# A change to a kernel

A Trainium2 kernel in Tile for eight cores. Each change is traced through the code before it is run; then its result is given, and at the end why.

## The inputs

From the reference program:

~~~python
D_MODEL = 1024
BATCH = 1
SEQ = 1024
DEPTH = 2
N_A = DEPTH // 2
N_B = DEPTH - N_A
HEAD_DIM = 64
N_HEADS = D_MODEL // HEAD_DIM
N_META = 16
BLOCK = 128
PAD = BLOCK - N_META
D_DECAY_LORA = max(32, int(round(1.8 * D_MODEL ** 0.5 / 32)) * 32)
D_AAA_LORA = max(32, int(round(1.8 * D_MODEL ** 0.5 / 32)) * 32)
D_MV_LORA = max(32, int(round(1.3 * D_MODEL ** 0.5 / 32)) * 32)
D_GATE_LORA = max(32, int(round(0.6 * D_MODEL ** 0.8 / 32)) * 32)
D_FF = int(math.ceil(8 * D_MODEL / 3 / 256)) * 256
CONV_WIDTH = 3
GN_EPS = 64e-5
RMS_EPS = 1e-6
kernel_name = "yoco_rwkv7_stickbreaking_hybrid"
~~~

The reference program's inputs, by name, type and shape, before any split over the cores:

~~~text
x: bfloat16 [1, 1024, 1024]
meta_tokens: bfloat16 [16, 1024]
norm_mix_g: bfloat16 [2, 1024]
norm_ffn_g: bfloat16 [2, 1024]
ffn_up: bfloat16 [2, 1024, 5632]
ffn_conv_w: bfloat16 [2, 3, 5632]
ffn_conv_b: bfloat16 [2, 5632]
ffn_down: bfloat16 [2, 2816, 1024]
rw_mix: bfloat16 [1, 6, 1024]
rw_wr: bfloat16 [1, 1024, 1024]
rw_wk: bfloat16 [1, 1024, 1024]
rw_wv: bfloat16 [1, 1024, 1024]
rw_wo: bfloat16 [1, 1024, 1024]
rw_w0: bfloat16 [1, 1024]
rw_w1: bfloat16 [1, 1024, 64]
rw_w2: bfloat16 [1, 64, 1024]
rw_a0: bfloat16 [1, 1024]
rw_a1: bfloat16 [1, 1024, 64]
rw_a2: bfloat16 [1, 64, 1024]
rw_g1: bfloat16 [1, 1024, 160]
rw_g2: bfloat16 [1, 160, 1024]
rw_kk: bfloat16 [1, 1024]
rw_ka: bfloat16 [1, 1024]
rw_rk: bfloat16 [1, 16, 64]
rw_lnx_g: bfloat16 [1, 1024]
rw_lnx_b: bfloat16 [1, 1024]
rw_v0: bfloat16 [0, 1024]
rw_v1: bfloat16 [0, 1024, 32]
rw_v2: bfloat16 [0, 32, 1024]
kv_norm_g: bfloat16 [1024]
sb_wk: bfloat16 [1024, 1024]
sb_wv: bfloat16 [1024, 1024]
sb_wq: bfloat16 [1, 1024, 1024]
sb_wo: bfloat16 [1, 1024, 1024]
final_norm_g: bfloat16 [1024]
~~~

## The kernel

This version passes the check below. Parts that the changes do not touch are left out, as marked.

~~~python
from contextlib import ExitStack
import numpy as np
import concourse.bass as bass
from concourse import mybir
from concourse.kernels.custom_comms.mesh import tile_mesh_alltoall_device
from concourse.libnrt import PhysicalAddress, get_dma_mask_from_physical, logical_to_physical_core_id
AF = mybir.ActivationFunctionType
OP = mybir.AluOpType
BF = mybir.dt.bfloat16
HF = mybir.dt.float16
F32 = mybir.dt.float32
G8 = [list(range(8))]
L, D, NM, T, NC_ = 1040, 1024, 16, 130, 8
E0 = T + 4
E1 = T + 2
FF, F2 = 2816, 5632
C = 64
NCH = 17
LP = NCH * C
NPAIR = 9
LN2 = float(np.log(2.0))
GN_EPS, RMS_EPS = 64e-5, 1e-6
def input_shard_spec():
    ax = ("core_a", "core_b", "hbm")
    return {
        "rw_kk": (None, ax),
        "rw_ka": (None, ax),
        "rw_rk": (None, ax, None),
        "rw_lnx_g": (None, ax),
        "rw_lnx_b": (None, ax),
    }
# ... lines 32 to 35 left out
    ident = (p == c).astype(np.float32)
# ... lines 37 to 50 left out
def kernel(tc, ins, outs):
    nc = tc.nc
    V, A, P, PE = nc.vector, nc.scalar, nc.gpsimd, nc.tensor
# ... lines 54 to 56 left out
    def evac(out, in_):
        flip[0] ^= 1
        if flip[0]:
            A.copy(out, in_)
        else:
            V.tensor_copy(out, in_)
# ... lines 63 to 66 left out
    with cpool as cp, wpool as wp:
        def slab_rows(w2d, k0, n=4, gate=None, gate_fn=None):
            t = wp.tile([128, 4, 1024], BF, name="slab", tag="slab")
            if gate is not None:
                (gate_fn or P.tensor_copy)(t[0:1, 0, 0:1], gate)
            nc.sync.dma_start(out=t[:, 0:n, :], in_=w2d[k0 * 128:(k0 + n) * 128, :].rearrange("(k p) n -> p k n", p=128))
            return t
        def slab_cols(w2d, c0, gate=None):
            t = wp.tile([128, 8, 512], BF, name="slabc", tag="slab")
            if gate is not None:
                P.tensor_copy(t[0:1, 0, 0:1], gate)
            nc.sync.dma_start(out=t[:], in_=w2d[:, c0:c0 + 512].rearrange("(k p) n -> p k n", p=128))
            return t
        def two(w2d, gate=None, gate_fn=None):
            return [slab_rows(w2d, 0, gate=gate, gate_fn=gate_fn), slab_rows(w2d, 4)]
        def ksl(slabs, kt, m):
            return slabs[kt // 4][:, kt % 4, m * 128:(m + 1) * 128]
        cst = cp.tile([128, cnp.shape[1]], HF, name="cst")
        A.dma_start(out=cst[:, 0:128], in_=cdram[:, 0:128])
        A.preload_act_table_set("natural_log_exp_and_others")
        def cc(name):
            o, n = coff[name]
            return cst[:, o:o + n]
        ident = cc("ident")
        identb = cp.tile([128, 128], BF, name="identb")
        V.tensor_copy(identb[:], ident)
        ones = cp.tile([128, 128], BF, name="ones")
        V.memset(ones[:], 1.0)
        mb = cp.tile([128, E0], BF, name="mb")
        V.memset(mb[:], 1.0)
        V.memset(mb[:, 0:2], 0.0)
        epsr = cp.tile([128, 1], F32, name="epsr")
        V.memset(epsr[:], RMS_EPS)
        epsg = cp.tile([128, 1], F32, name="epsg")
        V.memset(epsg[:], GN_EPS)
        bkk = cp.tile([128, 1], F32, name="bkk")
        V.memset(bkk[:], 10.0 * LN2)
        H = cp.tile([128, 8, E0], F32, name="H")
        VT = cp.tile([128, 112], F32, name="VT")
        CV = [cp.tile([128, 4, 44], F32, name=f"CV{i}") for i in range(2)]
        YG = cp.tile([128, 4 + LP], HF, name="YG")
# ... lines 108 to 110 left out
        rcv = {}
        for nme in "kvrg":
            rcv[nme] = rp.tile([128, LP], HF, name=f"r_{nme}")
            P.memset(rcv[nme][:, L:LP], 0.0)
        rwa = rp.tile([128, 2, LP], HF, name="r_wa")
# ... lines 116 to 118 left out
        AR = p1.tile([128, 2, LP], BF, name="AR")
        ARc = AR[:].rearrange("p a (c s) -> p a c s", s=C)
        PP = p1.tile([128, NCH, C + 1], F32, name="PP")
        aF = p1.tile([128, NCH, C], HF, name="aF")
        bt = p1.tile([128, NCH, C], BF, name="bt")
        kt = p1.tile([128, NCH, C], BF, name="kt")
        bh = p1.tile([128, NCH, C], HF, name="bh")
        kh = p1.tile([128, NCH, C], HF, name="kh")
        bvb = p1.tile([128, LP], HF, name="bvb")
        SS = p1.tile([128, NCH + 1, C], HF, name="SS")
# ... lines 129 to 133 left out
        ET = mybir.EngineType
        with tc.sbuf_pool(name="p0", bufs=1) as sp, tc.psum_pool(name="q0", bufs=8) as pp, tc.manual_schedule(engines={ET.PE, ET.Activation, ET.DVE, ET.SP}):
            def bank(dt=F32):
                return pp.tile([128, 512 if dt is F32 else 1024], dt, name="bk", tag="bk")
            xa = sp.tile([128, 1024], BF, name="xa")
            xm = sp.tile([22, 1024], BF, name="xm")
            offx = nc.s_assert_within(pid * T - 20 * s1, 0, 890, skip_runtime_bounds_check_because="core 0 starts at 0, core 7 at 890")
            xin = ins["x"][0]
            vA = sp.tile([64, 128], BF, name="vA")
            vB = p1.tile([32, 128], BF, name="vB")
            vC = sp.tile([5, 128], BF, name="vC")
# ... lines 145 to 149 left out
            w1t = sp.tile([128, 8, 64], BF, name="w1t")
            a1t = sp.tile([128, 8, 64], BF, name="a1t")
            g1t = sp.tile([128, 8, 160], BF, name="g1t")
            w2t = sp.tile([65, 1024], BF, name="w2t")
            a2t = sp.tile([65, 1024], BF, name="a2t")
# ... lines 155 to 160 left out
            def vec(t, nm, r0, n):
                nc.sync.dma_start(out=t[r0:r0 + n, :], in_=ins[nm][:].flatten().rearrange("(r p) -> r p", p=128))
# ... lines 163 to 175 left out
            vt = sp.tile([128, 64], F32, name="vt")
            vtb = sp.tile([128, 64], BF, name="vtb")
# ... lines 178 to 180 left out
            sq = sp.tile([128, 1024], BF, name="sq")
            ss = sp.tile([128, 2], F32, name="ss")
            V.memset(ss[:], 1.0)
            A.activation(sq[:], xa[:], AF.Square, accum_out=ss[:, 0:1])
            nm_ = sp.tile([22, 1024], HF, name="nm_")
            V.scalar_tensor_tensor(nm_[:], xm[:], 1.0, xm[:], OP.mult, OP.mult, accum_out=ss[0:22, 1:2])
            rs = sp.tile([128, 2], F32, name="rs")
            A.activation(rs[:], ss[:], AF.Ln, scale=1.0 / D, bias=epsr[:])
            A.activation(rs[:], rs[:], AF.Exp, scale=-0.5)
            na = sp.tile([128, 1024], HF, name="na")
            V.tensor_scalar(na[:], xa[:], rs[:, 0:1], None, OP.mult)
            V.tensor_scalar(nm_[:], xm[:], rs[0:22, 1:2], None, OP.mult)
            def vb(i, n, k=8):
                return vtb[:, i:i + k].unsqueeze(2).to_broadcast([128, k, n])
            xpn = sp.tile([128, 8, 154], HF, name="xpn")
            V.memset(xpn[:, :, 0:4], 0.0)
            b2 = bank(HF)
            for k in range(8):
                PE.transpose(b2[:, k * 22:(k + 1) * 22], nm_[:, k * 128:(k + 1) * 128], ident[0:22, 0:22])
            for q in range(2):
                b = bank(HF)
                for k in range(4 * q, 4 * q + 4):
                    PE.transpose(b[:, (k % 4) * 128:(k % 4 + 1) * 128], na[:, k * 128:(k + 1) * 128], ident)
                if q == 0:
                    V.tensor_tensor(xpn[:, 0:4, 20:148], b[:, 0:512].rearrange("p (k t) -> p k t", k=4), vb(0, 128, 4), OP.mult)
# ... lines 206 to 212 left out
            xpr = sp.tile([128, 8, 154], BF, name="xpr")
# ... lines 214 to 218 left out
            for k in range(8):
                PE.transpose(br[:, k * 22:(k + 1) * 22], xm[:, k * 128:(k + 1) * 128], identb[0:22, 0:22])
            A.copy(xpr[:, :, 20:148], b[:].rearrange("p (k t) -> p k t", k=8))
            r2v = br[:, 0:176].rearrange("p (k t) -> p k t", k=8)
            A.copy(xpr[:, :, 148:154], r2v[:, :, 0:6])
            A.copy(xpr[:, :, 4:20], r2v[:, :, 6:22])
            P.tensor_copy(H[:], xpr[:, :, bass.ds(off, E0)])
            ng = sp.tile([128, 8, T], HF, name="ng")
            dx = sp.tile([128, 8, T], HF, name="dx")
            V.tensor_copy(ng[:], xpn[:, :, bass.ds(off + 4, T)])
            V.tensor_tensor(dx[:], xpn[:, :, bass.ds(off + 3, T)], ng[:], OP.subtract)
            def mix_tile():
                return sp.tile([128, 8, T], HF, name="mx", tag="mx", bufs=4)
            def mixed_v(i):
                m = mix_tile()
                for k in range(8):
                    V.scalar_tensor_tensor(m[:, k, :], dx[:, k, :], vt[:, 16 + 8 * i + k:17 + 8 * i + k], ng[:, k, :], OP.mult, OP.add)
                return m
            def mixed_a(i):
                m = mix_tile()
                for k in range(8):
                    A.activation(m[:, k, :], dx[:, k, :], AF.Copy, scale=vt[:, 16 + 8 * i + k:17 + 8 * i + k])
                V.tensor_tensor(m[:], m[:], ng[:], OP.add)
                return m
            def mixed_p(i):
                m = mix_tile()
                P.tensor_tensor(m[:], dx[:], vb(16 + 8 * i, T), OP.mult)
                P.tensor_tensor(m[:], m[:], ng[:], OP.add)
                return m
            sndt = [wp.tile([128, 4096], HF, name="slabh", tag="slab") for _ in range(2)]
            snd = {}
            swa = sndt[0][:, 0:16 * T].rearrange("p (a k t) -> p a k t", k=8, a=2)
            for i, nme in enumerate("krvg"):
                o = 16 * T if i == 0 else (i - 1) * 8 * T
                snd[nme] = sndt[1 if i else 0][:, o:o + 8 * T].rearrange("p (k t) -> p k t", k=8)
            def a2a(nme):
                tile_mesh_alltoall_device(tc, by8(rcv[nme]), snd[nme], replica_groups=G8)
            xr = mixed_p(0)
            xw = mixed_v(1)
# ... lines 258 to 264 left out
            tw = sp.tile([65, T], HF, name="tw")
            ta = sp.tile([65, T], HF, name="ta")
            V.memset(tw[64:65, :], 1.0)
            V.memset(ta[64:65, :], 1.0)
            A.activation(tw[0:64, :], b[0:64, 0:T], AF.Tanh)
            A.copy(ta[0:64, :], b2[0:64, 0:T])
            xk = mixed_v(2)
            for ia, (nme, w2, tt, sc) in enumerate((("w", w2t, tw, -0.5 * float(np.exp(-0.5))), ("a", a2t, ta, -0.5))):
                tmp = sp.tile([128, 8, T], F32, name="tmp", bufs=2)
                for g in range(3):
                    m0, n = 3 * g, min(3, 8 - 3 * g)
                    b = bank()
                    for j in range(n):
                        PE.matmul(b[:, j * T:(j + 1) * T], w2[:, (m0 + j) * 128:(m0 + j + 1) * 128], tt[:], start=True, stop=True)
                    A.activation(tmp[:, m0:m0 + n, :], b[:, 0:n * T].rearrange("p (m t) -> p m t", m=n), AF.Tanh, scale=0.5)
                V.tensor_scalar(swa[:, ia], tmp[:], sc, sc, OP.mult, OP.add)
            tile_mesh_alltoall_device(tc, rwa[:, :, 0:L].rearrange("p a (r t) -> p a r t", r=8), swa, "R P a S F -> S P a R F", replica_groups=G8)
            xg = mixed_a(5)
            def proj(dst, slabs, src, g0=0, g1=3):
                for g in range(g0, g1):
                    m0, n = 3 * g, min(3, 8 - 3 * g)
                    b = bank()
                    for j in range(n):
                        for k in range(8):
                            PE.matmul(b[:, j * T:(j + 1) * T], ksl(slabs, k, m0 + j), src[:, k, :], start=(k == 0), stop=(k == 7))
                    A.copy(dst[:, m0:m0 + n, :], b[:, 0:n * T].rearrange("p (m t) -> p m t", m=n))
            proj(snd["k"], wk, xk)
            a2a("k")
            xv = mixed_v(3)
            b = bank(BF)
# ... lines 295 to 303 left out
            gs = wp.tile([128, 4096], BF, name="slabg", tag="slab")
            g2a, g2b = gs[:, 0:1024], gs[0:32, 1024:2048]
            cvr = gs[0:88, 2048:2560].rearrange("p (l a t) -> p l a t", l=2, a=2)
            tg1 = p1.tile([128, T], HF, name="tg1")
            tg2 = p1.tile([32, T], HF, name="tg2")
            A.activation(tg1[:], b[:, 0:T], AF.Tanh, scale=0.5)
            A.activation(tg2[:], b2[0:32, 0:T], AF.Tanh, scale=0.5)
            wv = [slab_rows(ins["rw_wv"][0], 0, gate=tg2[0:1, 0:1], gate_fn=A.copy)]
            V.tensor_scalar(tg1[:], tg1[:], 0.5, 0.5, OP.mult, OP.add)
            V.tensor_scalar(tg2[:], tg2[:], 0.5, 0.5, OP.mult, OP.add)
            A.preload_act_table_set("natural_log_exp_and_others")
            proj(snd["r"], wr, xr, 0, 2)
            ksq = bt
            A.activation(fl(ksq), rcv["k"][:], AF.Square, scale=kkv)
            proj(snd["r"], wr, xr, 2, 3)
            a2a("r")
            wv.append(slab_rows(ins["rw_wv"][0], 4, gate=snd["r"][0:1, 7, 0:1], gate_fn=A.copy))
            nc.sync.dma_start(out=g2a, in_=ins["rw_g2"][0, 0:128, :])
            nc.sync.dma_start(out=g2b, in_=ins["rw_g2"][0, 128:160, :])
            for nm, r0, n in (("norm_ffn_g", 0, 16), ("kv_norm_g", 16, 8), ("final_norm_g", 24, 8)):
                vec(vB, nm, r0, n)
            for l in range(2):
                nc.sync.dma_start(out=cvr[:, l, 0, :], in_=ins["ffn_conv_w"][l, 0:2, :].flatten().rearrange("(r p) -> r p", p=128))
                nc.sync.dma_start(out=cvr[0:44, l, 1, :], in_=ins["ffn_conv_w"][l, 2, :].rearrange("(r p) -> r p", p=128))
                nc.sync.dma_start(out=cvr[44:88, l, 1, :], in_=ins["ffn_conv_b"][l, :].rearrange("(r p) -> r p", p=128))
            cum = wp.tile([128, 2048], F32, name="slabf", tag="slab")[:, 0:LP]
            Pinv = wp.tile([128, 2048], F32, name="slabf", tag="slab")[:, 0:LP].rearrange("p (c s) -> p c s", s=C)
            rn = wp.tile([128, 2048], F32, name="slabf", tag="slab")[:, 0:LP]
            hb = wp.tile([128, 4096], HF, name="slabh", tag="slab")
# ... lines 333 to 339 left out
            k2 = wp.tile([128, 4096], HF, name="slabh", tag="slab")[:, 0:LP].rearrange("p (c s) -> p c s", s=C)
            k2f = k2.rearrange("p c s -> p (c s)")
            kam = sp.tile([128, 2], F32, name="kam")
# ... lines 343 to 346 left out
            V.memset(k2[:, L // C, L % C:], 0.0)
            V.tensor_tensor(by8(k2f), by8(rcv["k"]), by8(fl(t1)), OP.mult)
            for o, n in pieces:
                b = bank()
                PE.matmul(b[:, 0:n], cc("bones"), fl(ksq)[:, o:o + n], start=True, stop=True)
                V.tensor_scalar(rn[:, o:o + n], b[:, 0:n], 1e-24, float(2.0 ** 20), OP.max, OP.mult)
            for sl in (slice(0, 512), slice(512, LP)):
                A.activation(rn[:, sl], rn[:, sl], AF.Ln)
                A.activation(rn[:, sl], rn[:, sl], AF.Exp, scale=-0.5, bias=bkk[:])
            def keys1(lo, hi):
                V.scalar_tensor_tensor(kknf[:, lo:hi], rcv["k"][:, lo:hi], kkv, rn[:, lo:hi], OP.mult, OP.mult)
                hl = min(hi, L)
                V.tensor_tensor(nbf[:, lo:hl], kknf[:, lo:hl], rwa[:, 1, lo:hl], OP.mult)
            def keys2(lo, hi):
                c0, c1 = lo // C, hi // C
                V.tensor_tensor(aF[:, c0:c1], kkn[:, c0:c1], PP[:, c0:c1, 0:C], OP.mult)
                A.copy(ARc[:, 0, c0:c1], aF[:, c0:c1])
                V.tensor_tensor(bt[:, c0:c1], nb[:, c0:c1], Pinv[:, c0:c1], OP.mult)
                V.tensor_tensor(kt[:, c0:c1], k2[:, c0:c1], Pinv[:, c0:c1], OP.mult)
            def keys3(lo, hi):
                c0, c1 = lo // C, hi // C
                V.tensor_tensor(ARc[:, 1, c0:c1], rv["r"][:, c0:c1], PP[:, c0:c1, 1:C + 1], OP.mult)
            def keys4(lo, hi):
                c0, c1 = lo // C, hi // C
                V.tensor_tensor(bh[:, c0:c1], nb[:, c0:c1], Ph[:, c0:c1], OP.mult)
                V.tensor_tensor(kh[:, c0:c1], k2[:, c0:c1], Ph[:, c0:c1], OP.mult)
# ... lines 373 to 377 left out
            for kh_ in range(2):
                for g in range(3):
                    m0, n = 3 * g, min(3, 8 - 3 * g)
                    for j in range(n):
                        for k in range(4 * kh_, 4 * kh_ + 4):
                            PE.matmul(bvs[g][:, j * T:(j + 1) * T], ksl(wv, k, m0 + j), xv[:, k, :], start=(k == 0 and j == 0), stop=(k == 7), skip_group_check=True)
                    if kh_:
                        A.copy(snd["v"][:, m0:m0 + n, :], bvs[g][:, 0:n * T].rearrange("p (m t) -> p m t", m=n))
            a2a("v")
            brk = p1.tile([128, 128], HF, name="brk")
            mones = p1.tile([128, 128], HF, name="mones")
            cen = p1.tile([128, 128], HF, name="cen")
            gl = p1.tile([128, LP], HF, name="gl")
            bog = p1.tile([128, LP], HF, name="bog")
            V.tensor_scalar(brk[:], cc("bones"), rkv, None, OP.mult)
            V.tensor_scalar(mones[:], cc("bones"), 1.0 / 64, None, OP.mult)
            V.scalar_tensor_tensor(cen[:], cc("bones"), -1.0 / 64, ident, OP.mult, OP.add)
            def prep():
                keys1(512, LP)
                keys4(0, 512)
                yield
                keys2(512, LP)
                yield
                keys3(512, LP)
                keys4(512, LP)
                V.tensor_tensor(ch(bvb), rv["r"], k2, OP.mult)
                yield
                for g in range(3):
                    m0, n = 3 * g, min(3, 8 - 3 * g)
                    b = b1()
                    for j in range(n):
                        PE.matmul(b[:, j * T:(j + 1) * T], g2a[:, (m0 + j) * 128:(m0 + j + 1) * 128], tg1[:], start=True, stop=False)
                        PE.matmul(b[:, j * T:(j + 1) * T], g2b[:, (m0 + j) * 128:(m0 + j + 1) * 128], tg2[:], start=False, stop=True)
                    A.copy(snd["g"][:, m0:m0 + n, :], b[:, 0:n * T].rearrange("p (m t) -> p m t", m=n))
                    yield
                a2a("g")
                for l in range(2):
                    b = b1(BF)
                    PE.transpose(b[:, 0:88], cvr[:, l, 0, :], identb[0:88, 0:88])
                    PE.transpose(b[:, 88:176], cvr[:, l, 1, :], identb[0:88, 0:88])
                    if l == 0:
                        PE.transpose(b[:, 256:288], vB[:], identb[0:32, 0:32])
                        V.tensor_copy(VT[:, 16:48], b[:, 256:288])
                    A.copy(CV[l][:], b[:, 0:176].rearrange("p (a m) -> p a m", a=4))
                    yield
                yield
                yield
                P.tensor_scalar(gl[:], rcv["g"][:], lgv, None, OP.mult)
            wo0 = two(ins["rw_wo"][0], rcv["v"][0:1, 0:1], A.copy)
        with ExitStack():
            np_ = [128] * 8 + [64]
            flat = lambda t: t[:].rearrange("p c s -> p (c s)")
            btf, ktf, bhf, khf, aFf = flat(bt), flat(kt), flat(bh), flat(kh), flat(aF)
            with tc.sbuf_pool(name="p1b", bufs=5) as st, tc.psum_pool(name="q1b", bufs=8) as pp:
                def b1(dt=F32):
                    return pp.tile([128, 512 if dt is F32 else 1024], dt, name="b1", tag="b1")
                load = {"A": 0.0, "V": 0.0}
                def ev(out, in_, cols):
                    ca, cv = load["A"] + cols * 0.83 + 60, load["V"] + cols * 1.04 + 65
                    if ca <= cv:
                        load["A"] = ca
                        A.copy(out, in_)
                    else:
                        load["V"] = cv
                        V.tensor_copy(out, in_)
                def mm(out, l, r, start=False):
                    PE.matmul(out, l, r, start=start, stop=True, skip_group_check=True)
                hsl = [slice(64 * h, 64 * h + 64) for h in range(2)]
                def scan_chunk(c, QG):
                    j = c % 2
                    b = b1()
                    for h in range(2):
                        mm(b[hsl[h], 0:64], ident[hsl[h], hsl[h]], QG[hsl[h], j, 2, :], True)
                    for h in range(2):
                        mm(b[hsl[h], 0:64], QG[hsl[h], j, 0, :], SS[hsl[h], c, :])
                    V.scalar_tensor_tensor(SS[:, c + 1, :], SS[:, c, :], PP[:, c, C:C + 1], b[:, 0:64], OP.mult, OP.add)
                    load["V"] += 200
                fin = ((0, 512), (512, 384), (896, 192))
                def bonus(g):
                    o, n = fin[g]
                    bb = b1()
                    PE.matmul(bb[:, 0:n], brk[:], bvb[:, o:o + n], start=True, stop=True)
                    bo = st.tile([128, 512], HF, name="bo", bufs=1)
                    V.tensor_tensor(bo[:, 0:n], bb[:, 0:n], rcv["v"][:, o:o + n], OP.mult)
                    V.scalar_tensor_tensor(bog[:, o:o + n], bo[:, 0:n], lbv, rcv["g"][:, o:o + n], OP.add, OP.mult)
                    load["V"] += 2 * n
                    yield
                def finish(g, y):
                    o, n = fin[g]
                    yc = b1()
                    PE.matmul(yc[:, 0:n], cen[:], y[:, 0:n], start=True, stop=True)
                    y2 = st.tile([128, 512], BF, name="y2", bufs=2)
                    A.activation(y2[:, 0:n], yc[:, 0:n], AF.Square)
                    yg = st.tile([128, 512], HF, name="yg", bufs=2)
                    V.tensor_tensor(yg[:, 0:n], yc[:, 0:n], gl[:, o:o + n], OP.mult)
                    yield
                    va = b1()
                    PE.matmul(va[:, 0:n], mones[:], y2[:, 0:n], start=True, stop=True)
                    rs2 = st.tile([128, 512], F32, name="rs2", bufs=2)
                    A.activation(rs2[:, 0:n], va[:, 0:n], AF.Ln, bias=epsg[:])
                    rs3 = st.tile([128, 512], HF, name="rs3", bufs=2)
                    A.activation(rs3[:, 0:n], rs2[:, 0:n], AF.Exp, scale=-0.5)
                    yield
                    V.tensor_tensor(yg[:, 0:n], yg[:, 0:n], rs3[:, 0:n], OP.mult)
                    V.tensor_tensor(YG[:, 4 + o:4 + o + n], yg[:, 0:n], bog[:, o:o + n], OP.add)
                ys = [None] * 3
                def pair(p):
                    n = np_[p]
                    t0 = 128 * p
                    nch = n // 64
                    cd = [(c, d) for d in range(2) for c in range(nch)]
                    MK = st.tile([128, 2, 5, 64], HF, name="MK", bufs=9)
                    for d in range(2):
                        b = b1()
                        bv = b[:, 0:320].rearrange("p (a t) -> p a t", a=5)
                        for o in (0, 2, 4):
                            for c in range(nch):
                                hs = hsl[c ^ d]
                                tt = slice(t0 + 64 * c, t0 + 64 * c + 64)
                                if o < 4:
                                    mm(bv[hsl[c], o:o + 2, :], (ktf if o else btf)[hs, tt], AR[hs, :, tt], o == 0)
                                else:
                                    mm(bv[hsl[c], 4, :], AR[hs, 0, tt], btf[hs, tt])
                        V.tensor_tensor(MK[0:n, d], bv[0:n], cc("mask")[0:n].rearrange("p (a t) -> p a t", a=5), OP.mult)
                    load["V"] += 800
                    yield
                    def np_tile():
                        b = b1()
                        return b[:, 0:384].rearrange("p (h a t) -> p h a t", h=2, a=3), st.tile([128, 2, 3, 64], HF, name="NP", bufs=14)
                    bv, cur = np_tile()
                    for c, d in cd:
                        mm(bv[hsl[c], d, 0, :], MK[hsl[c], d, 0, :], MK[hsl[c], d, 4, :], d == 0)
                    for c, d in cd:
                        mm(bv[hsl[c], d, 1, :], MK[hsl[c], d, 4, :], MK[hsl[c], d, 0, :])
                    for c in range(nch):
                        mm(bv[hsl[c], :, 2, :], ident[hsl[c], hsl[c]], MK[hsl[c], :, 0, :])
                    for c in range(nch):
                        mm(bv[hsl[c], :, 2, :], ident[hsl[c], hsl[c]], cc("i64")[hsl[c]].unsqueeze(1).to_broadcast([64, 2, 64]))
                    ev(cur[0:n], bv[0:n], 384)
                    yield
                    for it in range(1, 5):
                        bv, nxt = np_tile()
                        last = it == 4
                        for c, d in cd:
                            mm(bv[hsl[c], d, 1 if last else 0, :], cur[hsl[c], d, 1, :], cur[hsl[c], d, 0, :], d == 0)
                        lo = 2 if last else 1
                        for c, d in cd:
                            mm(bv[hsl[c], d, lo:3, :], cur[hsl[c], d, 0, :], cur[hsl[c], d, lo:3, :])
                        for c in range(nch):
                            mm(bv[hsl[c], :, 2, :], ident[hsl[c], hsl[c]], cur[hsl[c], :, 2, :])
                        lo = 1 if last else 0
                        ev(nxt[0:n, :, lo:3, :], bv[0:n, :, lo:3, :], 128 * (3 - lo))
                        cur = nxt
                        yield
                    TM = st.tile([128, 4, 128], HF, name="TM", bufs=6)
                    b = b1(HF)
                    for i, src in enumerate((rcv["v"][:, t0:t0 + n], aFf[:, t0:t0 + n], bhf[:, t0:t0 + n], khf[:, t0:t0 + n])):
                        PE.transpose(b[0:n, i * 128:(i + 1) * 128], src, ident)
                    ev(TM[0:n], b[0:n, 0:512].rearrange("p (a c) -> p a c", a=4), 512)
                    b = b1()
                    bv = b[:, 0:256].rearrange("p (a h t) -> p a h t", a=2, h=2)
                    TX = st.tile([128, 2, 2, 64], HF, name="TX", bufs=6)
                    UW = st.tile([128, 2, 128], HF, name="UW", bufs=6)
                    QG = st.tile([128, 2, 4, 64], HF, name="QG", bufs=8)
                    for c, d in cd:
                        mm(bv[hsl[c], 0, d, :], cur[hsl[c], d, 1, :], cur[hsl[c], d, 2, :], d == 0)
                    for c in range(nch):
                        mm(bv[hsl[c], 0], ident[hsl[c], hsl[c]], cur[hsl[c], :, 2, :])
                    for c, d in cd:
                        mm(bv[hsl[c], 1, d, :], MK[hsl[c], d, 2, :], TM[hsl[c], 0, hsl[c ^ d]])
                    ev(TX[0:n], bv[0:n], 256)
                    yield
                    b = b1()
                    bv = b[:, 0:256].rearrange("p (h a t) -> p h a t", h=2, a=2)
                    for c, d in cd:
                        mm(bv[hsl[c], d, 0, :], TX[hsl[c], 0, d, :], TX[hsl[c], 1, d, :], d == 0)
                    for c, d in cd:
                        mm(bv[hsl[c], d, 1, :], TX[hsl[c], 0, d, :], TM[hsl[c], 1, hsl[c ^ d]])
                    ev(UW[0:n].rearrange("p h (a t) -> p h a t", a=2), bv[0:n], 256)
                    yield
                    bc = [b1() for _ in range(nch)]
                    for i in range(6):
                        if nch == 1 and i in (0, 2, 3):
                            continue
                        for d in range(2):
                            for c in range(nch):
                                hs, rs_ = hsl[c ^ d], hsl[c]
                                U, W = UW[rs_, d, 0:64], UW[rs_, d, 64:128]
                                TMi = lambda a: TM[rs_, a, hs]
                                l, r, o = ((W, TMi(2), 0), (W, MK[rs_, d, 1, :], 1), (TMi(2), U, 2), (TMi(3), TMi(0), 2), (U, MK[rs_, d, 1, :], 3), (TMi(0), MK[rs_, d, 3, :], 3))[i]
                                mm(bc[c][hs, 64 * o:64 * o + 64], l, r, i == 0 or (nch == 1 and i == 1))
                    for c in range(nch):
                        if nch == 2:
                            ev(QG[:, c].rearrange("p a t -> p (a t)"), bc[c][:, 0:256], 256)
                        else:
                            for o in (1, 3):
                                ev(QG[:, c, o, :], bc[c][:, 64 * o:64 * o + 64], 64)
                    yield
                    ready[p] = post(p, n, nch, QG)
                def post(p, n, nch, QG):
                    for c in range(2 * p, min(2 * p + nch, NCH - 1)):
                        scan_chunk(c, QG)
                        yield
                    g = 0 if p < 4 else 1 if p < 7 else 2
                    if ys[g] is None:
                        ys[g] = st.tile([128, 512], HF, name="ysb", bufs=3)
                    b = b1()
                    o = (p - (0, 4, 7)[g]) * 128
                    for j in range(nch):
                        tt = slice(128 * p + 64 * j, 128 * p + 64 * j + 64)
                        for h in range(2):
                            mm(b[hsl[h], 64 * j:64 * j + 64], SS[hsl[h], 2 * p + j, :], QG[hsl[h], j, 1, :], j == 0)
                        for h in range(2):
                            mm(b[hsl[h], 64 * j:64 * j + 64], SS[hsl[h], 2 * p + j, :], AR[hsl[h], 1, tt])
                    V.tensor_tensor(ys[g][:, o:o + n].rearrange("p (a t) -> p a t", t=64), b[:, 0:n].rearrange("p (a t) -> p a t", t=64), QG[:, 0:nch, 3, :], OP.add)
                    load["V"] += 200
                    if p in (3, 6, 8):
                        yield
                        yield from finish(g, ys[g])
                ready = {}
                order = [0, 1, 2, 3, 4, 5, 6, 7, 8]
                live, tick, done, tail = [], 0, 0, []
                while live or order or done < NPAIR or tail:
                    if order:
                        live.append(pair(order.pop(0)))
                    if tick == 0:
                        live.append(prep())
                    if tick in (11, 13, 15):
                        live.append(bonus((tick - 11) // 2))
                    tick += 1
                    for gen in list(live):
                        if next(gen, "end") == "end":
                            live.remove(gen)
                    if done in ready and len(tail) < 3:
                        tail.append(ready.pop(done))
                        done += 1
                    for gen in list(tail):
                        if next(gen, "end") == "end":
                            tail.remove(gen)
        p1stack.close()
        rstack.close()
        def a2a_tokens(sp, bank, src_ap, ne, name):
            wb = bank()
            for _ in range(9):
                PE.matmul(wb[:, 0:3 * ne], ones[:], src_ap[:, 0:3, :], start=True, stop=True)
            r = sp.tile([128, 8, ne], HF, name="rcv" + name)
            tile_mesh_alltoall_device(tc, r[:], src_ap, replica_groups=G8)
            return r
        def windows(buf, start, ne):
            a = buf[:, start:start + ne].unsqueeze(1).to_broadcast([128, 8, ne])
            return bass.AP(a.tensor, a.offset, [a.ap[0], [T, 8], [1, ne]])
        def add_proj(sp, bank, slabs, src, hv, ne):
            for g in range(3):
                m0, n = 3 * g, min(3, 8 - 3 * g)
                b = bank()
                for j in range(n):
                    for k in range(8):
                        PE.matmul(b[:, j * ne:(j + 1) * ne], ksl(slabs, k, m0 + j), src[:, k, :], start=(k == 0), stop=(k == 7))
                V.tensor_tensor(hv[:, m0:m0 + n, :], hv[:, m0:m0 + n, :], b[:, 0:n * ne].rearrange("p (m t) -> p m t", m=n), OP.add)
        def rstd(sp, bank, hv, ne, warm=0):
            b = bank()
            sq = sp.tile([128, 8, E0], BF, name="sqn")
# ... lines 640 to 644 left out
            for _ in range(warm):
                PE.matmul(wb[:, 0:3 * ne], ones[:], sq[:, 0:3, 0:ne], start=True, stop=True)
            r = sp.tile([128, E0], F32, name="rstd")
            A.activation(r[:, 0:ne], b[:, 0:ne], AF.Ln, scale=1.0 / D, bias=epsr[:])
            A.activation(r[:, 0:ne], r[:, 0:ne], AF.Exp, scale=-0.5)
            return r
        def prescaled(sp, hv, gi, ne, name):
            t = sp.tile([128, 8, ne], F32, name=name)
            for k in range(8):
                V.tensor_scalar(t[:, k, :], hv[:, k, :], VT[:, gi + k:gi + k + 1], None, OP.mult)
            return t
        def normed(out, hg, r, ne):
            for k in (0, 2, 4, 6):
                V.tensor_tensor(out[:, k:k + 2, :], hg[:, k:k + 2, :], r[:, 0:ne].unsqueeze(1).to_broadcast([128, 2, ne]), OP.mult)
        fw = {}
        def ffn_loads(lay, n0=0, n1=17, gate=None):
            up, dn = ins["ffn_up"][lay], ins["ffn_down"][lay]
            cb, dsl = fw.setdefault(lay, ({}, {}))
            for n, i in list(enumerate((0, 5, 6, "d0", 1, 7, "d1", 2, 8, "d2", 3, 9, "d3", 4, 10, "d4", "d5")))[n0:n1]:
                gt = gate if n < 10 else None
                if isinstance(i, int):
                    cb[i] = slab_cols(up, 512 * i, gt)
                else:
                    j = int(i[1])
                    dsl[j] = slab_rows(dn, 4 * j, min(4, 22 - 4 * j), gate=gt)
        def ffn(lay, hv, ne, mask, extra=None):
            no = ne - 2
# ... lines 672 to 676 left out
            with tc.sbuf_pool(name="ff", bufs=1) as sp, tc.psum_pool(name="fq", bufs=5) as pp, tc.manual_schedule(engines={mybir.EngineType.Activation}):
                def bank():
                    return pp.tile([128, 512], F32, name="bk", tag="bk")
# ... lines 680 to 684 left out
                hn = sp.tile([128, 8, ne], HF, name="hn")
                normed(hn, hg, r, ne)
                act = sp.tile([128, 22, no], HF, name="act")
                acc = [pp.tile([128, 512], F32, name=f"acc{i}", bufs=1) for i in range(3)]
# ... lines 689 to 696 left out
                def conv(m):
                    b = pre[m] if m in pre else bank()
                    for k in range(0 if m not in pre else 8, 8):
                        PE.matmul(b[:, 0:ne], cb[m // 4][:, k, (m % 4) * 128:(m % 4) * 128 + 128], hn[:, k, :], start=(k == 0), stop=(k == 7))
                    t = sp.tile([128, no], F32, name="cv", bufs=8)
                    A.activation(t[:], b[:, 2:ne], AF.Identity, scale=w[:, 2, m:m + 1], bias=w[:, 3, m:m + 1])
                    V.scalar_tensor_tensor(t[:], b[:, 1:ne - 1], w[:, 1, m:m + 1], t[:], OP.mult, OP.add)
                    V.scalar_tensor_tensor(t[:], b[:, 0:no], w[:, 0, m:m + 1], t[:], OP.mult, OP.add)
                    return t
                def gated(i, tg, tv):
                    sg = sp.tile([128, no], F32, name="sg", bufs=4)
                    A.activation(sg[:], tg[:], AF.Silu)
                    V.tensor_tensor(act[:, i, :], sg[:], tv[:], OP.mult)
                def down(i):
                    for m in range(8):
                        PE.matmul(acc[m // 3][:, (m % 3) * no:(m % 3) * no + no], dsl[i // 4][:, i % 4, m * 128:(m + 1) * 128], act[:, i, :], start=(i == 0 and m % 3 == 0), stop=(i == 21), skip_group_check=True)
                hist = []
                for i in range(22):
                    tg = conv(i)
                    tv = conv(22 + i)
                    hist.append((i, tg, tv))
                    if i >= 1:
                        gated(*hist[i - 1])
# ... lines 720 to 726 left out
                for g in range(3):
                    n = min(3, 8 - 3 * g)
                    V.tensor_tensor(ho[:, 3 * g:3 * g + n, :], ho[:, 3 * g:3 * g + n, :], acc[g][:, 0:n * no].rearrange("p (m t) -> p m t", m=n), OP.add)
            return ho
        with tc.sbuf_pool(name="w0", bufs=1) as sp, tc.psum_pool(name="w0q", bufs=4) as pp:
            bank = lambda: pp.tile([128, 512], F32, name="bk", tag="bk")
            yr = a2a_tokens(sp, bank, windows(YG, 0, E0), E0, "y")
            add_proj(sp, bank, wo0, yr, H, E0)
        rstack = ExitStack()
        rp = rstack.enter_context(tc.sbuf_pool(name="rcv1", bufs=1))
        rkq = rp.tile([128, 2, L], HF, name="r1_kq")
        rcv = {"v": rp.tile([128, L], HF, name="r1_v"), "k": rkq[:, 0, :], "q": rkq[:, 1, :]}
        OG = rp.tile([128, 2 + L], HF, name="OG")
# ... lines 740 to 743 left out
        def load_qkv():
            for n, w in (("k", ins["sb_wk"]), ("q", ins["sb_wq"][0]), ("v", ins["sb_wv"])):
                wsb[n] = []
                for i in range(2):
                    t = wp2.tile([128, 4, 1024], BF, name=f"w2_{n}{i}")
                    P.tensor_copy(t[0:1, 0, 0:1], H[0:1, 7, 0:1])
                    nc.sync.dma_start(out=t[:], in_=w[i * 512:(i + 1) * 512, :].rearrange("(k p) n -> p k n", p=128))
                    wsb[n].append(t)
        h2 = ffn(0, H, E0, None, load_qkv)
        wo1 = two(ins["sb_wo"][0])
        with tc.sbuf_pool(name="qk", bufs=1) as sp, tc.psum_pool(name="qkp", bufs=4) as pp, tc.manual_schedule(engines={mybir.EngineType.Activation}):
            bank = lambda: pp.tile([128, 512], F32, name="bk", tag="bk")
# ... lines 756 to 760 left out
            skq = sp.tile([128, 2, 8, T], HF, name="skq")
            xkv = sp.tile([128, 8, T], HF, name="xkv")
            xq = sp.tile([128, 8, T], HF, name="xq")
            normed(xkv, hgk, r, T)
            normed(xq, hgq, r, T)
            for nme, src in (("k", xkv), ("q", xq), ("v", xkv)):
                dst = sp.tile([128, 8, T], HF, name="s1v") if nme == "v" else skq[:, "kq".index(nme)]
                for g in range(3):
                    m0, n = 3 * g, min(3, 8 - 3 * g)
                    b = bank()
                    for j in range(n):
                        for k in range(8):
                            PE.matmul(b[:, j * T:(j + 1) * T], ksl(wsb[nme], k, m0 + j), src[:, k, :], start=(k == 0), stop=(k == 7))
                    bv = b[:, 0:n * T].rearrange("p (m t) -> p m t", m=n)
                    if nme == "q":
                        A.mul(dst[:, m0:m0 + n, :], bv, 0.125)
                    else:
                        evac(dst[:, m0:m0 + n, :], bv)
                if nme == "q":
                    tile_mesh_alltoall_device(tc, rkq[:].rearrange("p a (r t) -> p a r t", r=8), skq[:], "R P a S F -> S P a R F", replica_groups=G8)
                elif nme == "v":
                    tile_mesh_alltoall_device(tc, rcv["v"][:].rearrange("p (r t) -> p r t", r=8), dst[:], replica_groups=G8)
        wstack.close()
        ffn_loads(1, 0, 17, rcv["v"][0:1, 0:1])
        groups = [(0, 384), (384, 384), (768, 272)]
        with tc.sbuf_pool(name="at", bufs=1) as sp, tc.psum_pool(name="atq", bufs=3) as pp, tc.manual_schedule(engines={mybir.EngineType.Activation}):
            vtok = sp.tile([128, 9, 128], HF, name="vtok")
            for g in range(2):
                ks = range(8 * g, min(9, 8 * g + 8))
                b = pp.tile([128, 1024], HF, name="O", bufs=2)
                for k in ks:
                    n = min(128, L - 128 * k)
                    PE.transpose(b[0:n, (k % 8) * 128:(k % 8) * 128 + 128], rcv["v"][:, 128 * k:128 * k + n], ident)
                n = 128 if g == 0 else 16
                V.tensor_copy(vtok[0:n, ks[0]:ks[-1] + 1, :], b[0:n, 0:128 * len(ks)].rearrange("p (k c) -> p k c", c=128))
            am2 = cc("am").unsqueeze(1).to_broadcast([128, 2, 128])
            units = {}
            for q0, qn in groups:
                for kb in range((q0 + qn - 1) // 128, -1, -1):
                    kn = min(128, L - 128 * kb)
                    qs = max(q0, 128 * kb)
                    n = q0 + qn - qs
                    diag = 128 * kb >= q0
                    dn_ = min(128, n)
                    z = pp.tile([128, 2, 512], F32, name="z2")
                    for h in range(2):
                        hs = slice(64 * h, 64 * h + 64)
                        PE.matmul(z[0:kn, h, 0:n], rcv["k"][hs, 128 * kb:128 * kb + kn], rcv["q"][hs, qs:qs + n], start=True, stop=True)
                    ls = sp.tile([128, 2, n], HF, name=f"ls{q0}_{kb}")
                    sb_ = sp.tile([128, 2, n], HF, name=f"sb{q0}_{kb}")
# ... lines 811 to 815 left out
                    s32 = sp.tile([128, 2, 384], F32, name="s32", bufs=3)
# ... lines 817 to 829 left out
            def step(sd):
                q0, qn = sd["q0"], sd["qn"]
                if sd["first"]:
                    sd["D"] = pp.tile([128, 2, 512], F32, name="z2")
                    sd["O"] = pp.tile([128, 512], F32, name="O", bufs=2)
# ... lines 835 to 840 left out
                e = sp.tile([128, 2, 384], F32, name="e", bufs=3)
# ... lines 842 to 845 left out
                wt = sp.tile([128, 2, 384], HF, name="wt", bufs=3)
# ... lines 847 to 867 left out
        with tc.sbuf_pool(name="w1", bufs=1) as sp, tc.psum_pool(name="w1q", bufs=4) as pp:
            bank = lambda: pp.tile([128, 512], F32, name="bk", tag="bk")
# ... lines 870 to 872 left out
        mb1 = cp.tile([128, E1], BF, name="mb1")
        V.tensor_copy(mb1[:], mb[:, bass.ds(2 * s1, E1)])
        gp = tc.sbuf_pool(name="gather", bufs=1)
        ga = gp.__enter__().tile([65, 8, 2, 1024], BF, name="ga")
        P.memset(ga[:], 0.0)
        h4 = ffn(1, h2, E1, mb1[:])
        with tc.sbuf_pool(name="fin", bufs=1) as sp, tc.psum_pool(name="finq", bufs=4) as pp:
            bank = lambda dt=F32: pp.tile([128, 512 if dt is F32 else 1024], dt, name="bk", tag="bk")
            hgf = prescaled(sp, h4, 40, T, "hgf")
            r = rstd(sp, bank, h4, T)
            fn = sp.tile([128, 8, T], BF, name="fn")
            normed(fn, hgf, r, T)
            om = sp.tile([65, 2, 1024], BF, name="om")
# ... lines 886 to 909 left out
~~~

## The check

Each version is built for the chip and then run in the instruction-level simulator with its race detector on. The run must end, and the outputs must be finite and agree with the reference within bounds. A version can fail by a data race, a semaphore race, a deadlock, NaN or inf, wrong values, a read of memory that it has not written, or a refusal by the build. The simulator fills memory that was never written with NaN and refuses most reads of bytes that still belong to an earlier tile. Tile gives a tile its slot at its first write; tiles of one tag take their slots in the order in which the code first writes them, while other ready work may be reordered; a deadlock over slots is found when the kernel is built. The race detector takes semaphore waits and drains, with what follows from them, as order. Queue order serves between TensorE's matmuls and transposes, except in the row-tile case below; on another engine it does not order a compute instruction's write after an earlier compute instruction's read, whatever the distance. It also counts as data races, when nothing orders them, two engines on one PSUM bank and 32-partition quadrant, reads included; two matmuls from different row tiles of one tiling mode into one bank and quadrant; and two Pool instructions in which different Q7 cores both read or both write the same 16 partitions, the cores being counted from each operand's start partition. A wait on an engine's compute instruction covers its earlier compute instructions. Most reads of SBUF or PSUM bytes last written under another tensor's name are refused, padding included.

## Change 1, to the kernel above

~~~diff
--- before.py
+++ after.py
@@ -392,6 +392,18 @@
             V.tensor_scalar(brk[:], cc("bones"), rkv, None, OP.mult)
             V.tensor_scalar(mones[:], cc("bones"), 1.0 / 64, None, OP.mult)
             V.scalar_tensor_tensor(cen[:], cc("bones"), -1.0 / 64, ident, OP.mult, OP.add)
+            def gate():
+                for g in range(3):
+                    m0, n = 3 * g, min(3, 8 - 3 * g)
+                    b = b1()
+                    for j in range(n):
+                        PE.matmul(b[:, j * T:(j + 1) * T], g2a[:, (m0 + j) * 128:(m0 + j + 1) * 128], tg1[:], start=True, stop=False)
+                        PE.matmul(b[:, j * T:(j + 1) * T], g2b[:, (m0 + j) * 128:(m0 + j + 1) * 128], tg2[:], start=False, stop=True)
+                    A.copy(snd["g"][:, m0:m0 + n, :], b[:, 0:n * T].rearrange("p (m t) -> p m t", m=n))
+                    yield
+                a2a("g")
+                wo0.extend(two(ins["rw_wo"][0], rcv["g"][0:1, 0:1]))
+                yield
             def prep():
                 keys1(512, LP)
                 keys4(0, 512)
@@ -402,15 +414,6 @@
                 keys4(512, LP)
                 V.tensor_tensor(ch(bvb), rv["r"], k2, OP.mult)
                 yield
-                for g in range(3):
-                    m0, n = 3 * g, min(3, 8 - 3 * g)
-                    b = b1()
-                    for j in range(n):
-                        PE.matmul(b[:, j * T:(j + 1) * T], g2a[:, (m0 + j) * 128:(m0 + j + 1) * 128], tg1[:], start=True, stop=False)
-                        PE.matmul(b[:, j * T:(j + 1) * T], g2b[:, (m0 + j) * 128:(m0 + j + 1) * 128], tg2[:], start=False, stop=True)
-                    A.copy(snd["g"][:, m0:m0 + n, :], b[:, 0:n * T].rearrange("p (m t) -> p m t", m=n))
-                    yield
-                a2a("g")
                 for l in range(2):
                     b = b1(BF)
                     PE.transpose(b[:, 0:88], cvr[:, l, 0, :], identb[0:88, 0:88])
@@ -423,7 +426,7 @@
                 yield
                 yield
                 P.tensor_scalar(gl[:], rcv["g"][:], lgv, None, OP.mult)
-            wo0 = two(ins["rw_wo"][0], rcv["v"][0:1, 0:1], A.copy)
+            wo0 = []
         with ExitStack():
             np_ = [128] * 8 + [64]
             flat = lambda t: t[:].rearrange("p c s -> p (c s)")
@@ -529,11 +532,14 @@
                         ev(nxt[0:n, :, lo:3, :], bv[0:n, :, lo:3, :], 128 * (3 - lo))
                         cur = nxt
                         yield
-                    TM = st.tile([128, 4, 128], HF, name="TM", bufs=6)
-                    b = b1(HF)
-                    for i, src in enumerate((rcv["v"][:, t0:t0 + n], aFf[:, t0:t0 + n], bhf[:, t0:t0 + n], khf[:, t0:t0 + n])):
-                        PE.transpose(b[0:n, i * 128:(i + 1) * 128], src, ident)
-                    ev(TM[0:n], b[0:n, 0:512].rearrange("p (a c) -> p a c", a=4), 512)
+                    TM = st.tile([128, 2, 4, 64], HF, name="TM", bufs=6)
+                    for d in range(2):
+                        b = b1(HF)
+                        for i, src in enumerate((rcv["v"], aFf, bhf, khf)):
+                            for c in range(nch):
+                                hs = hsl[c ^ d]
+                                PE.transpose(b[hsl[c], 64 * i:64 * i + 64], src[hs, t0 + 64 * c:t0 + 64 * c + 64], ident[hs, hs])
+                        ev(TM[0:n, d], b[0:n, 0:256].rearrange("p (a c) -> p a c", a=4), 256)
                     b = b1()
                     bv = b[:, 0:256].rearrange("p (a h t) -> p a h t", a=2, h=2)
                     TX = st.tile([128, 2, 2, 64], HF, name="TX", bufs=6)
@@ -544,7 +550,7 @@
                     for c in range(nch):
                         mm(bv[hsl[c], 0], ident[hsl[c], hsl[c]], cur[hsl[c], :, 2, :])
                     for c, d in cd:
-                        mm(bv[hsl[c], 1, d, :], MK[hsl[c], d, 2, :], TM[hsl[c], 0, hsl[c ^ d]])
+                        mm(bv[hsl[c], 1, d, :], MK[hsl[c], d, 2, :], TM[hsl[c], d, 0, :])
                     ev(TX[0:n], bv[0:n], 256)
                     yield
                     b = b1()
@@ -552,7 +558,7 @@
                     for c, d in cd:
                         mm(bv[hsl[c], d, 0, :], TX[hsl[c], 0, d, :], TX[hsl[c], 1, d, :], d == 0)
                     for c, d in cd:
-                        mm(bv[hsl[c], d, 1, :], TX[hsl[c], 0, d, :], TM[hsl[c], 1, hsl[c ^ d]])
+                        mm(bv[hsl[c], d, 1, :], TX[hsl[c], 0, d, :], TM[hsl[c], d, 1, :])
                     ev(UW[0:n].rearrange("p h (a t) -> p h a t", a=2), bv[0:n], 256)
                     yield
                     bc = [b1() for _ in range(nch)]
@@ -563,7 +569,7 @@
                             for c in range(nch):
                                 hs, rs_ = hsl[c ^ d], hsl[c]
                                 U, W = UW[rs_, d, 0:64], UW[rs_, d, 64:128]
-                                TMi = lambda a: TM[rs_, a, hs]
+                                TMi = lambda a: TM[rs_, d, a, :]
                                 l, r, o = ((W, TMi(2), 0), (W, MK[rs_, d, 1, :], 1), (TMi(2), U, 2), (TMi(3), TMi(0), 2), (U, MK[rs_, d, 1, :], 3), (TMi(0), MK[rs_, d, 3, :], 3))[i]
                                 mm(bc[c][hs, 64 * o:64 * o + 64], l, r, i == 0 or (nch == 1 and i == 1))
                     for c in range(nch):
@@ -602,6 +608,7 @@
                         live.append(pair(order.pop(0)))
                     if tick == 0:
                         live.append(prep())
+                        live.append(gate())
                     if tick in (11, 13, 15):
                         live.append(bonus((tick - 11) // 2))
                     tick += 1
~~~

### Trace

1. The diff, hunk by hunk.
   - Hunk 1 adds generator `gate()`: three `b1()` banks, `g2a`/`g2b` matmuls, `A.copy` into `snd["g"]`, `a2a("g")`, then `wo0.extend(two(..., rcv["g"][0:1, 0:1]))` (two tiles of tag `slab`).
   - Hunk 2 removes the same loop and `a2a("g")` from `prep()`.
   - Hunk 3 turns the `wo0 = two(..., rcv["v"]..., A.copy)` of block `p0` into `wo0 = []`.
   - Hunk 4 reshapes `TM` from [128, 4, 128] to [128, 2, 4, 64] and replaces four full transposes in one bank by 64x64 transposes in one bank per `d`.
   - Hunks 5 to 7 re-index the three readers of `TM`.
   - Hunk 8 appends `gate()` to `live` at tick 0.

2. Names in `gate`. `b1` is bound in the `p1b` block before the `while` loop first steps the generator; `wo0 = []` has run by then too. `wo0` is a closure cell that is only mutated, so no local binding hides it. The generator yields after g = 0, 1, 2 (ticks 0, 1, 2), does `a2a` and `two` at tick 3, and ends at tick 4. The loop runs while `live` is non-empty, so it finishes. `add_proj(sp, bank, wo0, yr, H, E0)` then finds two slabs, and `ksl` indexes `slabs[kt // 4]` with 0 or 1. The list is complete.

3. Order of `a2a("g")` against readers of `rcv["g"]`. At tick 0 `live` is [pair 0, prep, gate]. `prep` now takes tick 0 keys1/keys4, tick 1 keys2, tick 2 keys3/keys4/`bvb`, ticks 3 and 4 the `cvr` transposes, 5 and 6 empty, tick 7 `P.tensor_scalar(gl[:], rcv["g"][:], lgv, ...)`. The all-to-all is traced at tick 3, so `gl` reads it in program order and Tile adds the wait. `bonus(0)` reads `rcv["g"]` at tick 11. Pair 3 enters at tick 3 and sets `ready[3]` at tick 12, so `finish(0)` follows both `gl` and `bog`. No read precedes its writer. Collective order on every core stays wa, k, r, v, g.

4. Operands of the moved gate matmuls. `tg1`, `tg2` live in `p1` and `g2a`, `g2b` in slab `gs`, all written in `p0`. Their matmuls have K = 128 then K = 32 into one bank, with `start=True, stop=False` then `start=False`. Each j clears bits of the bank before its own pair; the earlier j's group is already complete, and only bits are cleared, not data, as the Trainium skill's PSUM page states. `snd["g"]` is written over 8 x 130 elements in 3 + 3 + 2 pieces before `a2a("g")`. This closes as complete.

5. Can the `wo0` slabs read or overwrite a slot too early, or deadlock? No other `slab` tile is first written between the old place and the new one in the printed lines, so the order within the tag stands. The slot count is in left-out lines. Slots in question include `sndt[1]`, freed by `a2a("g")`, which precedes the request; `k2` and `Pinv`, whose last reads are in `prep` by tick 2; and `gs`, read until tick 4. Had the request to wait for `gs`, the tick 4 transpose needs only `cvr`, `identb` and a `b1` bank, none of which needs `wo0`. The old request, placed earlier, came in program order with fewer tiles free. No cycle appears.

6. The new gate copy: `(gate_fn or P.tensor_copy)(t[0:1, 0, 0:1], gate)` now runs on Pool. Both operands are SBUF, HF to BF, at start partition 0, so Q7 core 0 handles it. Its Pool neighbour `gl` also starts at partition 0, so the cores match the same partitions. Pool waits for the arrival of `rcv["g"]`; every core's sends precede that wait by data dependence, and no send depends on the copy. The following DMA overwrites the copied byte pair and is ordered by Tile. The second slab has no gate, and only waits for its slot.

7. Does the new transpose put two row tiles into one bank and quadrant? Line: `PE.transpose(b[hsl[c], 64 * i:64 * i + 64], src[hs, ...], ident[hs, hs])` with `hs = hsl[c ^ d]`. For d = 0: c = 0 reads partitions 0-63 and writes 0-63; c = 1 reads 64-127 and writes 64-127. For d = 1: c = 0 reads 64-127, writes 0-63; c = 1 reads 0-63, writes 64-127. In each bank each quadrant sees one row tile only, for all i = 0..3. The bank is taken inside `for d`, so the two d never share one. The Trainium skill's PSUM page says different quadrants of one bank may be accessed together. When a bank is reused, the evacuation stands between old and new matmuls, so the order is not queue order alone. The suspicion is closed by `b = b1(HF)` being inside the d loop.

8. Legality of the small transposes. All four sources, `rcv["v"]`, `aFf`, `bhf`, `khf`, are HF, and the output bank is HF. Rows start at 0 or 64 and output partitions at 0 or 64; the MK step already multiplies from `hs` into `hsl[c]` at those positions. `ident[hs, hs]` is the diagonal block, an identity on the same partitions as the input. Each output is a unit-step run of 64 two-byte elements starting at 128i bytes, so each pair fills an aligned word as that page requires. Columns 0-255 fit the 1024 element bank. The printed lines show no earlier `PE.transpose` from partition 64; the operand rules above cover it.

9. The values. Old `TM[hsl[c], a, hsl[c ^ d]]` held tokens of chunk c by channels of half c ^ d. New `TM[hsl[c], d, a, :]` is the transpose of `src[hsl[c ^ d], t0 + 64c : +64]`, the same block. For p = 0, d = 1, c = 1: channels 0-63, tokens 64-127, rows 64-127. For p = 4, t0 = 512, the same with `aF`, `bh`, `kh` written by ticks 1 and 2. Readers: `TM[hsl[c], d, 0, :]`, `TM[hsl[c], d, 1, :]`, and `TM[rs_, d, a, :]` with `rs_ = hsl[c]`. The lambda is called in the same iteration, so d is current. All agree.

10. Last pair, p = 8: n = 64, nch = 1, t0 = 1024. Only c = 0 runs; d = 1 takes `src[64:128, 1024:1088]`, ending at LP = 1088. Padding of `rcv["v"]` is set by `P.memset(rcv[nme][:, L:LP], 0.0)`. `ev(TM[0:64, d], b[0:64, 0:256]...)` reads only written rows. Reads use `hsl[0]`, written for both d.

11. Banks and bytes. `TM` is 2 x 4 x 64 x 2 = 1024 bytes per partition, as before. Each pair takes one more `b1`, evacuated directly by `ev`, so at most a few of 8 are held between a first write and its last read. The two `ev` calls may go to ACT and DVE, but on separate banks and disjoint `TM` halves. The changed `load` totals can move later copies between engines; for p = 8 two `ev` calls read one `bc[0]`, and Tile serialises two engines on a bank of one tensor.

12. Forecast. No step left a fault. The riskiest new access is the cross-half transpose into a shared bank, closed by giving each d its own `b1(HF)`. The remaining risks are the unseen slot count and acceptance of a partition-64 transpose. The version is expected to pass.

Verdict before the run: it passes the check (chance of passing: 87 in 100).

### Result

The version passed the check.

## Why change 1 passed

A near version read memory that it had not written, or went out of bounds:

~~~text
concourse.bass_interp.WorkerFailure: Worker process crashed during simulation: 1 (exit code 1), 6 (exit code 1), 8 (exit code 1)
Worker 1 raised RuntimeError: Attempt to read data for sbuf tensor r_g_138 (id: 21) accessed memory that's uninitialized
(The other workers' errors are in this exception's `raised`, and on stderr.)
~~~

From that version to this one:

~~~diff
--- before.py
+++ after.py
@@ -403,4 +403,5 @@
                     yield
                 a2a("g")
+                wo0.extend(two(ins["rw_wo"][0], rcv["g"][0:1, 0:1]))
                 yield
             def prep():
@@ -426,5 +427,5 @@
                 yield
                 P.tensor_scalar(gl[:], rcv["g"][:], lgv, None, OP.mult)
-            wo0 = two(ins["rw_wo"][0], rcv["g"][0:1, 0:1])
+            wo0 = []
         with ExitStack():
             np_ = [128] * 8 + [64]
~~~

The weak place is the gate read of the `wo0` loads. `two(ins["rw_wo"][0], rcv["g"][0:1, 0:1])` copies one element of `rcv["g"]` into the first slab. Before `a2a("g")`, the printed lines write `rcv["g"]` only by `P.memset(rcv[nme][:, L:LP], 0.0)`, columns 1040 to 1087; column 0 comes from the all-to-all.

Here `gate()` issues `a2a("g")` at tick 3 and then, in the same step, `wo0.extend(...)`. The copy therefore follows its writer in program order, and Tile makes it wait. `wo0 = []` leaves no earlier read, and the list holds two slabs before `add_proj` uses it.

The near version had the same read at the end of the `p0` block, before the loop that steps `gate()`. A read traced before its writer gets no dependency on it. The message names `r_g_138`, matching `name=f"r_{nme}"`, as uninitialized. It names no instruction; the reader is the gate copy, the only read of `rcv["g"]` that the two versions place differently, since `gl` and `bonus` come after `a2a("g")` in both.

The original kernel was protected by gating on `rcv["v"]`, after `a2a("v")`.

The deciding rule, that a read needs an earlier-traced writer, comes from the code and Tile's tracing; the refusal comes from the message. Behaviour on a chip: not run.

The trace in hindsight. The forecast was right. Steps 2, 3 and 6 carry the result: `a2a("g")` and `two` both at tick 3, in that order, and the Pool copy waiting for the arrival. Step 3 tested only `gl` and `bonus(0)` as readers; the gate copy was closed in step 6 in half a sentence, without noting that its place after `a2a("g")` is what protects it. Step 12 ranked the transpose higher. Step 5 rested on a slot count in left-out lines, and its comparison with the old request was a guess. The pass settles, for the simulator, the slot doubt and the transposes from partition 64.

To carry over. When a load is gated on a different receive buffer, check that the collective filling that buffer is traced before the gate read, generator steps included; a memset of the padding does not cover the gated element.
